# A change to a kernel

A Trainium2 kernel in raw Bass. Each change is traced through the code before it is run; then its result is given, and at the end why.

## The inputs

From the reference program:

~~~python
D_MODEL = 1024
BATCH = 1
SEQ = 512
DEPTH = 2
ROPE_THETA = 10000.0
QBLOCK = 128
NORM_EPS = 1e-6
NEG_INF = -1e30
MLA_HEADS = 8
MLA_Q_LORA = 384
MLA_KV_LORA = 256
MLA_NOPE = 64
MLA_ROPE = 32
MLA_V = 64
SWA_HEADS = 8
SWA_KV_HEADS = 2
SWA_HD = 64
SWA_WINDOW = 128
DIFF_HEADS = 4
DIFF_HD = 64
FOX_HEADS = 8
FOX_HD = 64
FORGET_BIAS_MEAN = 3.0
EVEN_WIDTH = MLA_HEADS * MLA_V + SWA_HEADS * SWA_HD
ODD_WIDTH = DIFF_HEADS * 2 * DIFF_HD + FOX_HEADS * FOX_HD
EVEN_SPLITS = [MLA_Q_LORA, MLA_KV_LORA, MLA_ROPE, SWA_HEADS * SWA_HD,
               SWA_KV_HEADS * SWA_HD, SWA_KV_HEADS * SWA_HD, EVEN_WIDTH]
ODD_SPLITS = [DIFF_HEADS * 2 * DIFF_HD, DIFF_HEADS * 2 * DIFF_HD, DIFF_HEADS * 2 * DIFF_HD,
              FOX_HEADS * FOX_HD, FOX_HEADS * FOX_HD, FOX_HEADS * FOX_HD, FOX_HEADS, ODD_WIDTH]
EVEN_IN = sum(EVEN_SPLITS)
ODD_IN = sum(ODD_SPLITS)
DEPTH_2 = 1
HEAD_DIM = D_MODEL // 16
NSA_HEADS = 6
NSA_KV_GROUPS = 2
CMP_BLOCK = 32
CMP_STRIDE = 16
def setup_inputs(seed=0):
    out = dict(first_inputs(seed))
    for name, value in second_inputs(seed + 1).items():
        if name != "x":
            out[name + "_2"] = value
    return out
def setup_inputs(seed=0):
    import zlib
    import numpy as np
    out = dict(_drawn_inputs(seed))
    spreads = {}
    factors = {'b_ada': 2.783,
     'g_pre': 4.689,
     'g_post': 5.957,
     'ev_q_norm': 8.0,
     'ev_kv_norm': 8.0,
     'ev_sinks': 8.0,
     'od_subln': 8.0,
     'cmp_pos_2': 8.0,
     'w_ck1_2': 4.346,
     'w_ck2_2': 4.326,
     'hg_norm_w_2': 5.814,
     'rel_bias_2': 4.435}
    for name, (base, spread) in spreads.items():
        noise = np.random.default_rng([zlib.crc32(name.encode()), seed]).standard_normal(out[name].shape)
        drawn = base * np.exp(spread * noise) if base else spread * noise
        out[name] = jnp.asarray(drawn.astype(out[name].dtype))
    for name, factor in factors.items():
        out[name] = (out[name] * factor).astype(out[name].dtype)
    return out
~~~

## The kernel

This version passes the check below. Parts that the changes do not touch are left out, as marked.

~~~python
from contextlib import ExitStack
import math
import numpy as np
import concourse.bass as bass
from concourse import mybir
F32 = mybir.dt.float32
ALU = mybir.AluOpType
ACT = mybir.ActivationFunctionType
AX = mybir.AxisListType
P = 128
D = 1024
S = 512
T = S // P
# ... lines 14 to 17 left out
MN = 64
# ... lines 19 to 23 left out
CB, CS = 32, 16
NC = (S - CB) // CS + 1
# ... lines 26 to 29 left out
CLAMP = 80.0
NLEV = 7
HB = 64
HP = 3
GW = NLEV * HB
ADA = 3 * D
def bucket_onehots():
    dist = np.arange(-511, 513)
    n = np.maximum(dist, 0)
    large = 16 + (np.log(np.maximum(n, 1).astype(np.float32) / np.float32(16))
                  / np.float32(math.log(128 / 16)) * np.float32(16)).astype(np.int32)
    b = np.where(n < 16, n, np.clip(large, 0, 31))
    b = np.where(dist < 0, 32, b)
    fwd = (np.arange(33)[:, None] == b[None, :]).astype(np.float32)
    return np.ascontiguousarray(fwd[:, 1022:382:-1])
def constants():
    c = {}
    for name, dim in (("head", 64), ("lat", RD)):
        inv = 1.0 / (np.float32(10000.0) ** (np.arange(0, dim, 2, dtype=np.float32) / np.float32(dim)))
        ang = np.arange(S, dtype=np.float32)[:, None] * inv[None, :].astype(np.float32)
        cos, sin = np.cos(ang).astype(np.float32), np.sin(ang).astype(np.float32)
        c[f"cos_{name}"] = np.concatenate([cos, cos], 1)
        c[f"sin_{name}"] = np.concatenate([-sin, sin], 1)
    q, k = np.arange(P)[:, None], np.arange(P)[None, :]
    zero = np.zeros((P, S - P), np.float32)
    c["causal"] = np.concatenate([zero, np.where(k <= q, 0, NEG).astype(np.float32)], 1)
    c["strict"] = np.concatenate([zero, np.where(k < q, 0, NEG).astype(np.float32)], 1)
    c["window"] = np.concatenate([np.where(k > q, 0, NEG), np.where(k <= q, 0, NEG)], 1).astype(np.float32)
    c["ident"] = np.eye(P, dtype=np.float32)
    lev = []
    s, t = np.arange(P)[:, None] % HB, np.arange(HB)[None, :]
    for l in range(NLEV - 1):
        h = 1 << l
        lev.append((s // (2 * h) == t // (2 * h)) & (s % (2 * h) < h) & (t % (2 * h) >= h))
    lev.append(s == t)
    c["levels"] = np.concatenate(lev, 1).astype(np.float32)
    end = np.arange(NC) * CS + CB - 1
    ok = (np.arange(S)[:, None] >= end[None, :]).astype(np.float32)
    c["cmp_ok"] = ok
    c["onehot_r"] = bucket_onehots()
    return c
def finish_tile(L, i):
# ... lines 72 to 88 stand in the diff
     (("w", "fk"), [("fk", m) for m in range(4)]),
     (("w", "fv"), [("fv", i) for i in range(T)]),
     (("w", "gate1", 1), [("gate1", 1, i) for i in range(T)]),
     (("wo", 1, 0), []),
     (("wo", 1, 1), finish_tile(1, 0) + finish_tile(1, 1) + finish_tile(1, 2) + next_input(2, 0))],
    [(("w", "nz"), [("nz", i) for i in range(1, T)]),
     (("w", "sbqk"), [("sbq", 0), ("sbq", 1), ("sbk", 0), ("sbk", 1)]),
     (("w", "sbvz"), [("sbvz", i) for i in range(T)]),
     (("w", "hf"), [("hf", m) for m in range(3)]),
     (("w", "hz"), [("hz", i) for i in range(T)]),
# ... lines 99 to 108 stand in the diff
    names = [t for _, tiles in FILLERS[L] for t in tiles]
    counts, done = [], []
    for n, steps in SPREAD[L]:
        mine, names = names[:n], names[n:]
        ends, total = [], 0
        for t in mine:
            total += UNITS.get(t[0], KT)
            ends.append((total, t))
        at = 0
        for k in range(1, steps + 1):
            upto = total * k // steps
            counts.append(upto - at)
            done.append([t for e, t in ends if at < e <= upto])
            at = upto
    assert not names
    return counts, done
# ... lines 125 to 131 stand in the diff
    def transposes(name):
        jobs.extend((name, i) for i in range(T))
    def last_tile(L):
        jobs.extend(finish_tile(L, T - 1))
        chunk_end[("wo", L, 0)] = chunk_end[("wo", L, 1)] = len(jobs)
        for i in LEFT[L]:
            jobs.extend(next_input(L + 1, i))
    def fillers(L):
        for name, tiles in FILLERS[L]:
            chunk(name, tiles)
    jobs.append(("cols",))
    for c in range(4):
        if c == 3:
            jobs.extend(("hT", 0, k) for k in range(HT_FIRST))
        chunk(("ada", 0, c), [("adas", 0, c)])
        jobs.append(("adac", 0, c))
    jobs.extend(("hT", 0, k) for k in range(HT_FIRST, KT))
    chunk(("w", "cq"), [("cq", i) for i in range(T)])
    chunk(("w", "ckv"), [("ckv", i) for i in range(T)])
    jobs.append(("relrow", 0))
    jobs.append(("relrow", 1))
    transposes("cqT")
    transposes("ckvT")
    for w, t in (("uq", "mqT"), ("ukv", "mkT")):
        u = []
        for i in range(T + 1):
            if i < T:
                u += [(w, i, 0), (w, i, 1)]
            if i >= 1:
                u += [(t, i - 1, 0), (t, i - 1, 1)]
        chunk(("w", w), u)
    def with_transposes(a, b, ahead=()):
        u = []
        for i in range(T):
            if i == T - 1:
                u.extend(ahead)
            u.append((a, i))
            if i >= 1:
                u.append((b, i - 1))
        return u + [(b, T - 1)]
    chunk(("w", "sq"), with_transposes("sq", "sqT"))
    chunk(("w", "skv"), with_transposes("skv", "skT"))
    jobs.append(("gate0", 0, 0))
    fillers(0)
    last_tile(0)
    chunk(("w", "dq"), with_transposes("dq", "dqT", next_input(1, T - 1)))
    chunk(("w", "dk"), with_transposes("dk", "dkT"))
    chunk(("w", "dv"), [("dv", i) for i in range(T)])
    jobs.extend([("gate1", 0, 0), ("gate1", 0, 1)])
    fillers(1)
    last_tile(1)
    chunk(("w", "kvc"), [("vs", i) for i in range(T - 1)] + next_input(2, T - 1)
          + [("kc",), ("vc",), ("ks",), ("vs", T - 1)])
    chunk(("w", "kw"), [("kw",)] + [("vwg", i) for i in range(T)])
    chunk(("w", "nq"), [("nq", m) for m in range(3)])
    chunk(("w", "ck1"), [("ckh",)])
    chunk(("w", "cv1"), [("cvh",)])
    jobs.extend([("kcT",), ("vcT", 0), ("vcT", 1), ("nz", 0)])
    fillers(2)
    chunks.extend([("wo", 2, 0), ("wo", 2, 1)])
    for c in range(T + 1):
        if c < T - 1:
            jobs.append(("kbT", c))
        if c:
            jobs.extend([("mT", 2, c - 1, 0), ("mT", 2, c - 1, 1), ("y", 2, c - 1, 0), ("y", 2, c - 1, 1)])
        if c < T - 1:
            jobs.append(("st", c))
    chunk_end[("wo", 2, 0)] = chunk_end[("wo", 2, 1)] = len(jobs)
    return jobs, chunks, chunk_end
def attention_plan(L):
    groups = []
    if L == 0:
        for i in range(T):
            groups += [(kind, i, [[(kind, h, i)] for h in range(NH)]) for kind in ("mla", "swa")]
    elif L == 1:
        groups += [("dif", i, [[("dif", 2 * h, i), ("dif", 2 * h + 1, i)] for h in range(DH)]) for i in range(T)]
        groups += [("fox", i, [[("fox", h, i)] for h in range(NH)]) for i in range(T)]
    else:
        for i in range(T):
            groups += [(kind, i, [[(kind, h, i)] for h in range(NSH)]) for kind in ("cmp", "sel", "win")]
        groups += [("sb", i, [[("sb", h, i)] for h in range(SBH)]) for i in range(T)]
# ... lines 213 to 218 stand in the diff
HG_EARLY = (78, 84)
LOOK = 2
_CONSTS = ["cos_head", "sin_head", "cos_lat", "sin_lat", "causal", "strict", "window", "ident",
           "levels", "cmp_ok", "onehot_r"]
def two_block_kernel(nc, A, C, out):
    jobs, chunks, chunk_end = pr_plan()
    prn = {name: n for n, name in enumerate(jobs)}
    beside = {t for L in range(3) for _, tiles in FILLERS[L] for t in tiles}
    beside |= {("gate0", 0, 0), ("gate1", 0, 0), ("gate1", 0, 1), ("nz", 0)}
    bank_of, nth, per_bank, turn = [], [], [0] * 8, [0, 0]
    for name in jobs:
        few = name in beside or name[0] in ("kbT", "st") or name[:2] in (("mT", 2), ("y", 2))
        b = turn[few] % (2 if few else 8)
        turn[few] += 1
        per_bank[b] += 1
        bank_of.append(b)
        nth.append(per_bank[b])
    with ExitStack() as ctx:
        def sb(name, shape):
            return ctx.enter_context(nc.sbuf_tensor(name, shape, F32))
        def bank(name):
            return ctx.enter_context(nc.psum_tensor(name, [P, 512], F32))
        def sem(name):
            return ctx.enter_context(nc.semaphore(name))
        PR = [bank(f"PR{i}") for i in range(2)]
        SCB = ctx.enter_context(nc.psum_tensor("SC", [P, 1024], F32))
        PTB = ctx.enter_context(nc.psum_tensor("PT", [P, 1024], F32))
        SC = [SCB[:, 0:512], SCB[:, 512:1024]]
        PT = [PTB[:, 0:512], PTB[:, 512:1024]]
        GB = [v[:, :].rearrange("p (r n) -> p r n", r=2) for v in (SCB, PTB)]
        OB = [bank(f"OB{i}") for i in range(2)]
        JB = PR + SC + PT + OB
        ring = sb("ring", [P, RING, WCOLS])
        x = sb("x", [P, T, D])
        hT = sb("hT", [P, KT, S])
        tok = sb("tok", [P, T, D])
        stage = sb("stage", [P, 3072])
        pts = sb("pts", [P, 2, 512])
        t1 = sb("t1", [P, 512])
        t2 = sb("t2", [P, 512])
        d1 = sb("d1", [P, 512])
# ... lines 260 to 287 left out
        lamr = sb("lamr", [P, 4, 64])
        lam = sb("lam", [P, 8])
        subln = sb("subln", [P, 2 * MN])
        rsum = sb("rsum", [P, 16, NH])
        nmax = sb("nmax", [P, 16, NH])
        esink = sb("esink", [P, 16, NH])
        fbias = sb("fbias", [NH, 1])
        fr = sb("fr", [P, 16])
        lam_ss = sb("lam_ss", [P, T])
        arena = sb("arena", [P, 17984])
        def carve(sizes):
            at, got = 0, {}
            for name, shape, rows in sizes:
                n = int(np.prod(shape))
                v = arena[0:rows, at:at + n]
                if len(shape) == 2:
                    v = v.rearrange("p (a b) -> p a b", a=shape[0])
                if len(shape) == 3:
                    v = v.rearrange("p (a b c) -> p a b c", a=shape[0], b=shape[1])
                got[name] = v
                at += n
            assert at <= 17600, at
            return got
        a0 = carve([("mqT", (NH, S), MQ), ("mkT", (NH, S), MQ), ("mV", (T, NH * MN), P),
                    ("sqT", (4, S), P), ("skT", (S,), P), ("sV", (T, P), P), ("krr", (T, RD), P),
                    ("cqT", (3, S), P), ("ckvT", (2, S), P)])
        a1 = carve([("dqT", (DH, S), P), ("dkT", (DH, S), P), ("dV", (T, 512), P),
                    ("fqT", (NH, S), MN + 2), ("fkT", (NH, S), MN + 2), ("fV", (T, 512), P)])
        a2 = carve([("nqT", (3, S), P), ("ksT", (S,), P), ("kwT", (S,), P), ("vs", (T, P), P),
                    ("vw", (T, P), P), ("B", (NSH, S), P), ("sbq", (2, S), P), ("sbk", (2, S), P),
                    ("sbv", (T, 256), P), ("hgt", (T * NSH * NC,), P), ("hq", (3, S), P),
                    ("key", (3, S), P), ("b", (3, S), P), ("hi", (T, 384), P),
                    ("gates", (T, 18), P), ("kcT", (NC,), P), ("vc", (NG, MN), NC),
                    ("cmpok", (T, NC), P), ("hk", (NG * NC,), P), ("hv", (NG * NC,), P),
                    ("ck2", (MN,), P), ("cv2", (MN,), P)])
        kvC = {n: arena[:, o:o + 1024].rearrange("p (g t) -> p g t", g=NG)
               for n, o in (("k", 6656), ("v", 7680))}
        relrow = arena[0:NSH, 16384:17024]
        onehot_r = arena[0:33, 17024:17664]
        tbl = arena[0:33, 17664:17664 + NSH]
        blk = {"k": stage[:, 0:992].rearrange("p (c n) -> p c n", c=16),
# ... lines 329 to 335 stand in the diff
        att = [att_all[:, 256 * n:256 * n + 256].rearrange("p (r t) -> p r t", r=2) for n in range(2)]
        ybuf2 = spare[:, 0:2048].rearrange("p (b n) -> p b n", b=2)
        kbT = arena[:, 6144:6528]
        dec = [arena[:, 6528 + 4 * r:6531 + 4 * r] for r in range(2)]
        state = arena[:, 6656:7040].rearrange("p (m e) -> p m e", m=3)
        hgnorm = arena[:, 17600:17984]
        gm = stage[:, 0:2 * GW].rearrange("p (r n) -> p r n", r=2)
        levels = grow[:, 0:GW]
        lng = arena[:, 7680:8704]
        lnb = arena[:, 8704:9728]
        cqn = stage[:, 0:1536].rearrange("p (i n) -> p i n", i=T)
        ckvn = stage[:, 1536:2560].rearrange("p (i n) -> p i n", i=T)
        qtok = stage[:, 0:1536].rearrange("p (b n) -> p b n", b=2)
        ktok = stage[:, 1536:3072].rearrange("p (b n) -> p b n", b=2)
        rtok = stage[:, 0:1024].rearrange("p (b n) -> p b n", b=2)
        rktok = stage[:, 1024:1280].rearrange("p (b n) -> p b n", b=2)
        bgate = arena[:, 13440:14464]
        gpost = arena[:, 14464:15488]
        strip_sums = [arena[:, 15488:16000], arena[:, 17408:17920]]
        grows = [arena[:, 16384:17408], grow]
        zm = stage[:, 0:1024].rearrange("p (b n) -> p b n", b=2)
        pb = stage[:, 1024:3072].rearrange("p (b n) -> p b n", b=NP)
        frow = arena[0:NH, 16384:16896]
        nfrow = arena[0:NH, 16896:17408]
        pr_done = sem("pr_done")
        pr_free = [sem(f"pr_free{i}") for i in range(8)]
        w_in = [sem(f"w_in{i}") for i in range(RING)]
        v_in = sem("v_in")
        x_in = sem("x_in")
        c_in = sem("c_in")
        oh_in = sem("oh_in")
        row_in = sem("row_in")
        l1_in = sem("l1_in")
        l2_in = sem("l2_in")
        hg_in = sem("hg_in")
        ln_in = sem("ln_in")
        frow_in = sem("frow_in")
        rel_out = sem("rel_out")
        rep_out = sem("rep_out")
        rel_in = sem("rel_in")
        y_out = sem("y_out")
        act_seq = sem("act_seq")
# ... lines 378 to 429 left out
        for L in range(3):
            for g, (kind, i, vus) in enumerate(plan[L]):
                for j, sus in enumerate(vus):
                    v_no[L, g, j] = len(v_units)
                    for su in sus:
                        s_no[su] = len(s_units)
                        s_units.append((L, g, su, len(v_units)))
                    v_units.append((L, g, j, sus))
# ... lines 438 to 440 left out
        for v, e in enumerate(v_units):
            if e[3][0][0] in ("dif", "cmp"):
                post_no[v] = len(post_no)
        def steps(L):
            mine = [v for v, e in enumerate(v_units) if e[0] == L]
            s_all = [s for s, e in enumerate(s_units) if e[0] == L]
# ... lines 447 to 496 left out
        def take(eng, name):
            p = prn[name]
            eng.wait_ge(pr_done, p + 1)
# ... lines 500 to 509 left out
                eng.wait_ge(pr_free[b], nth[last])
        def freed(eng, name):
            p = prn[name]
            eng.wait_ge(pr_free[bank_of[p]], nth[p])
        def used(eng, name):
            eng.wait_ge(pr_done, prn[name] + 1)
        OFF1 = {n: o for n, o in zip(("dq", "dk", "dv", "fq", "fk", "fv", "ff", "gate"),
                                     (0, 512, 1024, 1536, 2048, 2560, 3072, 3080))}
        def wsrc(w, c0, n):
            return w[:, c0:c0 + n].rearrange("(k p) n -> p k n", p=P)
        def chunk_parts(name):
            kind = name[0]
            if kind == "ada":
                return KT, 512, [(slice(0, 512), wsrc(A["w_ada"][name[1]], 512 * name[2], 512))]
            if kind == "wo":
                w = {0: A["ev_w_out"][0], 1: A["od_w_out"][0], 2: A["w_out_2"][0]}[name[1]]
                return KT, 512, [(slice(0, 512), wsrc(w, 512 * name[2], 512))]
            n = name[1]
            ev, od, w2 = A["ev_w_in"][0], A["od_w_in"][0], A["w_in_2"][0]
            if n in ("uq", "ukv"):
                w = A["ev_w_uq"][0] if n == "uq" else A["ev_w_ukv"][0]
                return w.shape[0] // P, w.shape[1], [(slice(0, w.shape[1]), wsrc(w, 0, w.shape[1]))]
            if n in ("ck1", "cv1"):
                w = A["w_ck1_2" if n == "ck1" else "w_cv1_2"][0]
                return 16, P, [(slice(0, P), wsrc(w, 0, P))]
            if n == "nq":
                w = w2[:, 0:384].rearrange("(k p) (g m d) -> m p k g d", p=P, g=NG, m=3)
                return KT, 384, [((m, g), w[m][:, :, g, :]) for m in range(3) for g in range(NG)]
            at = {"cq": (ev, 0, 384), "ckv": (ev, 384, 288), "sq": (ev, 672, 512), "skv": (ev, 1184, 256),
                  "kvc": (w2, 384, 512), "kw": (w2, 896, 274), "nz": (w2, 1170, 384),
                  "sbqk": (w2, 1554, 512), "sbvz": (w2, 2066, 512), "hq": (w2, 2578, 384),
                  "hf": (w2, 2962, 384), "hi": (w2, 3346, 384), "hz": (w2, 3730, 384)}
            if n in at:
                w, c0, n_ = at[n]
            elif n == "gate0":
                w, c0, n_ = ev, 1440 + 512 * name[2], 512
            elif n == "gate1":
                w, c0, n_ = od, OFF1["gate"] + 512 * name[2], 512
            else:
                w, c0, n_ = od, OFF1[n], 8 if n == "ff" else 512
            return KT, n_, [(slice(0, n_), wsrc(w, c0, n_))]
        schedule = [filler_schedule(L) for L in range(3)]
# ... lines 552 to 564 stand in the diff
        scr = nc.dram_tensor("rel_rows", [NSH, P, 640], F32, kind="Internal").ap()
        block = ctx.enter_context(nc.Block())
# ... lines 567 to 574 stand in the diff
                    sp.dma_start(gpost, rows(A["g_post"], D)).then_inc(row_in, 16)
                    drained(sp, ("relrow", 1))
                    sp.dma_start(one, relrow).then_inc(rel_out, 16)
                if c == ("ada", 0, 5):
                    sp.wait_ge(rel_out, 16)
                    sp.dma_start(scr, bass.AP(one.tensor, one.offset, [[640, NSH], [0, P], [1, 640]])).then_inc(rep_out, 16)
                if c == ("ada", 1, 4):
                    drained(sp, ("adag", 0, 1))
                    sp.dma_start(bgate, rows(A["b_ada"], D, ADA + 2 * D)).then_inc(row_in, 16)
                    sp.dma_start(gpost, rows(A["g_post"], D, D)).then_inc(row_in, 16)
                for where, src in chunk_parts(c)[2]:
                    if isinstance(where, tuple):
# ... lines 587 to 593 stand in the diff
                    sp.dma_start(a2["B"], bass.AP(scr.tensor, scr.offset + P - 1,
                                                  [[639, P], [640 * P, NSH], [1, S]])).then_inc(rel_in, 16)
            for i in range(T):
                sp.wait_ge(x_s, 2 * T + i + 1)
                sp.dma_start(out[0, i * P:i * P + P, :], x[:, i, :]).then_inc(y_out, 16)
            sp.wait_ge(y_out, 16 * T)
        @block.tensor
        def _(pe):
            count = [0]
            def begin(name):
                p = prn[name]
                assert p == count[0], (name, p, count[0])
                count[0] += 1
                if nth[p] > 1:
# ... lines 608 to 614 stand in the diff
                    mm = pe.matmul(dst, lhs(k), rhs(k), start=(k == 0), stop=(k == K - 1))
                return mm
            def token_major(name, W, i, c0, n, src=hT, K=KT):
                b = begin(name)
                contract(b[:, 0:n], lambda k: src[:, k, i * P:i * P + P], lambda k: W[:, k, c0:c0 + n],
                         K).then_inc(pr_done, 1)
            def feature_major(name, W, c0, m=P):
                b = begin(name)
                contract(b[0:m, :], lambda k: W[:, k, c0:c0 + m], lambda k: hT[:, k, :], KT).then_inc(pr_done, 1)
            def transposes(name, srcs, m=P):
                b = begin(name)
                for j, s in enumerate(srcs):
                    tr = pe.transpose(b[0:m, j * P:j * P + P], s, ident[:, :])
                tr.then_inc(pr_done, 1)
            FEATURE = {"fq": P, "fk": P, "ff": NH, "sbq": P, "sbk": P, "hf": P, "hq": P}
            WIDTH = {"nz": 384, "hi": 384, "hz": 384}
            def ready_input(L, i):
                if L == 2:
                    pe.wait_ge(x_s, T + i + 1)
                else:
                    pe.wait_ge(xn_s, T + i + 1)
            def mixed_ready(L, i):
                for g in range(2):
                    freed(pe, ("mT", L, i, g))
            def input_ready(L, i):
                for g in range(2):
                    freed(pe, ("hT", L, i, g))
            def tile_matmuls(name):
                kind = name[0]
                if kind in ("mT", "hT"):
                    L, i, g = name[1:]
                    if kind == "mT" and g == 0:
                        pe.wait_ge(ob_free, g_no[L, 2 * i + 1 if L == 0 else T + i] + 1)
                    if kind == "hT":
                        ready_input(L, i)
                    rows_ = x if name[:2] == ("hT", 2) else tok
                    transposes(name, [rows_[:, i, (4 * g + j) * P:(4 * g + j + 1) * P] for j in range(4)])
                    yield
                    return
                if kind == "y":
                    L, i, h = name[1:]
                    mixed_ready(L, i)
                W = None if kind in ("adac", "adag") else weights(("wo", L, h) if kind == "y" else chunk_of[name])
                b = begin(name)
                if kind == "adac":
                    freed(pe, ("adas", *name[1:]))
                    sums = strip_sums[STRIP_CHUNKS.index(name[1:]) % 2]
                    for m in range(4):
                        mm = pe.matmul(b[:, m:m + 1], sums[:, m * P:m * P + P], pick[:, :], start=True, stop=True)
                    mm.then_inc(pr_done, 1)
                    yield
                    return
                if kind == "adag":
                    freed(pe, ("adas", name[1], name[2] + 4))
                    sums = strip_sums[STRIP_CHUNKS.index((name[1], name[2] + 4)) % 2]
                    pe.matmul(b[:, :], pick[:, :].to_broadcast([P, P]), sums, start=True,
                              stop=True).then_inc(pr_done, 1)
                    yield
                    return
                if kind == "adas":
                    w = P // STRIPS
                    for k in range(KT):
# ... lines 677 to 679 left out
                        if k == KT - 1:
                            mm.then_inc(pr_done, 1)
# ... lines 682 to 684 left out
                for k in range(KT):
# ... lines 686 to 694 left out
                    if k == KT - 1:
                        mm.then_inc(pr_done, 1)
# ... lines 697 to 707 left out
            def attention(L):
                def values(v):
# ... lines 710 to 718 left out
                    for n, vb in enumerate(blocks):
# ... lines 720 to 729 left out
                for r, (v, (_, g, j, sus), new) in enumerate(steps(L)):
# ... lines 731 to 762 left out
            def output_tile(i):
                for g in range(2):
                    b = begin(("mT", 2, i, g))
                    for j in range(4):
# ... lines 767 to 770 left out
                        if j == 3:
                            tr.then_inc(pr_done, 1)
                        yield
                drained(pe, ("mT", 2, i, 1))
                for h in range(2):
                    W = weights(("wo", 2, h))
                    b = begin(("y", 2, i, h))
                    for k in range(KT):
                        mm = pe.matmul(b[:, :], hT[:, k, i * P:i * P + P], W[:, k, :], start=(k == 0), stop=(k == KT - 1))
                        if k == KT - 1:
                            mm.then_inc(pr_done, 1)
                        yield
            def last_tile(L):
# ... lines 784 to 787 left out
                for name in finish_tile(L, T - 1):
                    whole_tile(name)
                for i in LEFT[L]:
                    for name in next_input(L + 1, i):
# ... lines 792 to 794 left out
            pe.transpose(b[:, 0:77], vrows[:, :], ident[0:77, 0:77]).then_inc(pr_done, 1)
            pe.wait_ge(pool_seq, 1)
            pe.wait_ge(cond_s, 1)
            for c in range(4):
                if c == 3:
                    make_hT(upto=HT_FIRST)
                W = weights(("ada", 0, c))
                b = begin(("adas", 0, c))
# ... lines 803 to 807 left out
                mm.then_inc(pr_done, 1)
                freed(pe, ("adas", 0, c))
                b = begin(("adac", 0, c))
# ... lines 811 to 813 left out
                mm.then_inc(pr_done, 1)
# ... lines 815 to 823 left out
            for r in range(2):
                b = begin(("relrow", r))
                pe.matmul(b[0:NSH, 0:320], tbl, onehot_r[:, 320 * r:320 * r + 320],
                          start=True, stop=True).then_inc(pr_done, 1)
# ... lines 828 to 834 left out
            for w, src, K, n, tr_name, tile in (("uq", a0["cqT"], 3, 384, "mqT", qtok),
                                                ("ukv", a0["ckvT"], 2, 512, "mkT", ktok)):
                W = weights(("w", w))
                for i in range(T + 1):
                    if i < T:
                        for g in range(2):
                            token_major((w, i, g), W, i, n * g, n, src, K)
# ... lines 842 to 846 left out
            def roped(name, n, nt, tile):
                W = weights(("w", name[0]))
                for i in range(T + 1):
                    if name[0] == "dq" and i < T:
                        if i == T - 1:
                            for job in next_input(1, i):
# ... lines 853 to 861 left out
            whole_tile(("gate0", 0, 0))
            banks_back(pe, ("gate0", 0, 0))
# ... lines 864 to 879 left out
            for job in next_input(2, T - 1):
                whole_tile(job)
            input_ready(2, T - 1)
            for n, name in enumerate((("kc",), ("vc",), ("ks",))):
# ... lines 884 to 893 left out
            for n, name in (("k", "ckh"), ("v", "cvh")):
# ... lines 895 to 897 left out
                contract(b[:, 0:NG * NC], lambda k: W[:, k, :], lambda k: blk[n][:, k, :], 16).then_inc(pr_done, 1)
            drained(pe, ("cvh",))
            b = begin(("kcT",))
            pe.matmul(b[0:MN, 0:NG * NC], a2["ck2"], a2["hk"], start=True, stop=True).then_inc(pr_done, 1)
            for g in range(NG):
                b = begin(("vcT", g))
                pe.matmul(b[0:NC, 0:MN], a2["hv"][:, g * NC:g * NC + NC], a2["cv2"],
                          start=True, stop=True).then_inc(pr_done, 1)
# ... lines 906 to 909 left out
            drained(pe, ("hi", T - 1))
# ... lines 911 to 914 left out
            for c in range(T):
# ... lines 916 to 939 left out
                def outputs(m):
# ... lines 941 to 950 left out
                    for r in range(2):
                        h = 2 * m + r
                        mm = pe.matmul(OB[c % 2][:, h * MN:h * MN + MN], att[n % 2][:, r, :],
                                       a2["hi"][:, c, h * MN:h * MN + MN],
# ... lines 955 to 972 left out
                if c < T - 1:
                    drained(pe, ("kbT", c))
                    b = begin(("st", c))
                    for m in range(3):
                        mm = pe.matmul(b[:, m * P:m * P + P], kbT[:, m * P:m * P + P],
                                       a2["hi"][:, c, m * P:m * P + P], start=True, stop=True)
                    mm.then_inc(pr_done, 1)
# ... lines 980 to 982 left out
        def _(act):
# ... lines 984 to 998 left out
            def copy(dst, src, scale=1.0):
                return act.activation(dst, src, ACT.Copy, scale=scale)
# ... lines 1001 to 1009 left out
            def exp_neg(name, n):
                t = (t1, t2)[len(gates_seen) % 2][:, 0:n]
                gates_seen.append(name)
# ... lines 1013 to 1053 left out
            def tile_done(name):
                kind = name[0]
                if kind in ("gate0", "gate1"):
# ... lines 1057 to 1081 left out
                elif kind == "hf":
                    chains.append(forget_tile(name[1]))
# ... lines 1084 to 1089 left out
                elif kind == "y":
                    chains.append(residual_chain(*name[1:3]))
# ... lines 1092 to 1104 left out
            def attention(L):
# ... lines 1106 to 1112 left out
                for r_, (v, (_, g, j, sus), new) in enumerate(steps(L)):
                    for s in new:
# ... lines 1115 to 1123 left out
                        if su[0] == "sb":
# ... lines 1125 to 1129 left out
                            pending.append(s)
                            continue
# ... lines 1132 to 1154 left out
                    if L == 2 and r_ in HG_EARLY:
                        exponentials(HG_EARLY.index(r_))
# ... lines 1157 to 1189 left out
            for src in (A["c"], A["b_ada"][0:1, 0:2 * D], A["b_ada"][1:2, 0:2 * D], A["g_pre"],
                        A["ev_q_norm"], A["ev_kv_norm"], A["cmp_pos_2"][0]):
                n = int(np.prod(src.shape)) // P
                act.dma_start(vrows[at:at + n, :], bass.AP(src.tensor, src.offset, [[P, n], [1, P]])).then_inc(v_in, 16)
# ... lines 1194 to 1243 left out
            tile_done(("gate0", 0, 0))
# ... lines 1245 to 1318 left out
        def _(pool):
# ... lines 1320 to 1328 left out
            drained(pool, ("adag", 1, 1))
# ... lines 1330 to 1370 left out
            nsa = [g for g, e in enumerate(plan[2]) if e[0] != "sb"][-1]
# ... lines 1372 to 1377 left out
            used(pool, ("hi", T - 1))
# ... lines 1379 to 1388 left out
        def _(dve):
# ... lines 1390 to 1412 left out
            def rsqrt(src, n, width, eps):
                say(ts(rv[:, 0:n], src, 1.0 / width, ALU.mult, eps, ALU.add), rs_v, "rs_v")
# ... lines 1415 to 1481 left out
            def modulation(L, c):
                b = take(dve, ("adac", L, c))
                if c == 0 and L:
                    drained(dve, ("hT", L - 1, KT - 1))
                release(tt(modc[:, 4 * c:4 * c + 4], b[:, 0:4], bcol[:, L, 4 * c:4 * c + 4], ALU.add),
                        ("adac", L, c))
# ... lines 1488 to 1494 left out
            def rope(dst, src, nh, w, cos, sin):
# ... lines 1496 to 1498 left out
                link(tt(a, src, spread(cos, nh), ALU.mult))
                link(tt(b[:, :, 0:h], src[:, :, h:w], spread(sin[:, 0:h], nh), ALU.mult))
                link(tt(b[:, :, h:w], src[:, :, 0:h], spread(sin[:, h:w], nh), ALU.mult))
                return a, b
            def norm_tile(name, i, width, dst):
                b = take(dve, name)
                hear(sq_s, "sq_s")
                rsqrt(ss[:, 0:1], 1, width, EPS)
                return b, ts(dst, b[:, 0:width], rr[:, 0:1], ALU.mult)
# ... lines 1508 to 1510 left out
            def sigmoid(name, c0, n):
                b = take(dve, name)
                t = (t1, t2)[len(gates_seen) % 2]
                gates_seen.append(name)
                say(ts(t[:, 0:n], b[:, c0:c0 + n], -SIG_CLAMP, ALU.max), sil_c, "sil_c")
                return b, t
            def silu(name, c0, n, dst):
                b, t = sigmoid(name, c0, n)
                late.append((name, dst, b[:, c0:c0 + n], t[:, 0:n]))
            def finish_gates():
                for name, dst, z, t in late:
                    hear(sil_s, "sil_s")
                    release(tt(dst, z, t, ALU.mult), name)
                late.clear()
            def tile_done(name):
                kind, i = name[0], name[-1]
                if kind in ("gate0", "gate1"):
                    silu(name, 0, 512, tok[:, i, 512 * name[1]:512 * name[1] + 512])
                elif kind == "adac":
                    modulation(name[1], name[2])
                elif kind == "adas":
                    b = take(dve, name)
                    release(dve.tensor_copy(strip_sums[STRIP_CHUNKS.index(name[1:]) % 2], b[:, :]), name)
                elif kind == "adag":
# ... lines 1535 to 1564 left out
                elif kind == "hi":
                    b = take(dve, name)
                    release(dve.tensor_copy(a2["hi"][:, i, :], b[:, 0:384]), name)
                elif kind == "hz":
                    silu(name, 0, 384, tok[:, i, 640:1024])
                elif kind == "hf":
                    chains.append(forget_tile(i))
# ... lines 1572 to 1576 left out
                elif kind == "y" and i == 1:
                    result_half(*name[1:3])
                    chains.append(residual_chain(*name[1:3]))
# ... lines 1580 to 1603 left out
            def finish_group(L, g, part=0):
# ... lines 1605 to 1618 left out
                elif kind == "dif" and part == 0:
# ... lines 1620 to 1626 left out
                    late_group.append((L, g))
# ... lines 1628 to 1637 left out
                else:
                    br = ("cmp", "sel", "win").index(kind)
                    link(dve.reciprocal(fr[:, 0:NSH], rsum[:, row, 0:NSH]))
                    gate = a2["gates"][:, i, br:18:3]
                    link(tt(fr[:, 0:NSH], fr[:, 0:NSH], gate, ALU.mult))
# ... lines 1643 to 1654 left out
            def attention(L):
# ... lines 1656 to 1658 left out
                        s = pending.pop()
                        n = score_operands(s_units[s][2])[4]
                        z, l = zm[:, s % 2, 0:n], (t1, t2)[s % 2][:, 0:n]
                        hear(sb_l, "sb_l")
                        link(stt(d1[:, 0:n], z, 0.0, l, ALU.max, ALU.add))
                        link(dve.tensor_tensor_scan(d2[:, 0:n][:, ::-1], d1[:, 0:n][:, ::-1],
                                                    d1[:, 0:n][:, ::-1], 0.0, ALU.add, ALU.bypass))
                        say(stt(z, d2[:, 0:n], -1.0, z, ALU.mult, ALU.add), sb_a, "sb_a")
                for r_, (v, (_, g, j, sus), new) in enumerate(steps(L)):
                    for s in new:
                        _, sg, su, _ = s_units[s]
                        _, _, mask, scale, n = score_operands(su)
                        row, c = g_no[L, sg] % 16, su[1]
                        if su[0] != "sb":
                            stick_tail()
                        dve.wait_ge(s_done, s + 1)
                        if s >= 2:
                            dve.wait_ge(p_done, s - 1)
                        z = zm[:, s % 2, 0:n]
                        if su[0] == "sb":
                            give(tt(z, SC[s % 2][:, 0:n], mask, ALU.add), masked, s + 1)
                            stick_tail()
                            pending.append(s)
                            continue
                        start = sink[:, 1, c:c + 1] if su[0] == "swa" else 3.0e38
                        give(dve.tensor_tensor_reduce(out=z, in0=SC[s % 2][:, 0:n], in1=mask, scale=-scale,
                                                      scalar=start, op0=ALU.add, op1=ALU.min,
                                                      accum_out=nmax[:, row, c:c + 1]), masked, s + 1)
                    if s_units[-1][0] == L and s_no[sus[-1]] + LOOK >= len(s_units) - 1:
                        stick_tail()
                    s = s_no[sus[-1]]
                    n = score_operands(sus[-1])[4]
                    row = g_no[L, g] % 16
                    if sus[-1][0] == "dif":
                        c = sus[0][1]
                        dve.wait_ge(p_done, s + 1)
                        link(dve.reciprocal(fr[:, 8:9], rsum[:, row, c + 1:c + 2]))
                        link(stt(fr[:, 8:9], fr[:, 8:9], rsum[:, row, c:c + 1], lam[:, 5:6], ALU.mult, ALU.mult))
                        give(stt(pb[:, s % NP, 0:n], pb[:, s % NP, 0:n], fr[:, 8:9], pb[:, (s - 1) % NP, 0:n],
                                 ALU.mult, ALU.add), post, post_no[v] + 1)
                    if sus[-1][0] == "cmp":
# ... lines 1700 to 1712 stand in the diff
                finish_group(L, len(plan[L]) - 1)
            def last_tile(L):
                i = T - 1
                yb = tok[:, i, :]
                mixed_half(L, i)
                for chain in chains:
                    for _ in chain:
                        pass
                result_half(L, i)
                for n in LEFT[L]:
                    input_half(L + 1, n)
                hear(sq_s, "sq_s")
                rsqrt(ss[:, 0:1], 1, D, EPS)
                link(stt(yb, yb, rr[:, 0:1], grows[L][:, :], ALU.mult, ALU.mult))
                say(tt(x[:, i, :], x[:, i, :], yb, ALU.add), x_s, "x_s")
                if L == 0:
                    square_sum(i)
                    normalise_tile(i)
            b = take(dve, ("cols",))
            release(dve.tensor_copy(cols[:, :], b[:, 0:77]), ("cols",))
            say(ts(cond[:, :], cT[:, :], -CLAMP, ALU.max), exp_b, "exp_b")
            hear(exp_c, "exp_c")
            link(ts(cond[:, :], cond[:, :], 1.0, ALU.add))
            link(dve.reciprocal(cond[:, :], cond[:, :]))
            say(tt(cond[:, :], cT[:, :], cond[:, :], ALU.mult), cond_s, "cond_s")
            link(dve.tensor_reduce(pick[:, :], ident[:, ::P // STRIPS], AX.X, ALU.add))
            def first_sums(c):
                b = take(dve, ("adas", 0, c))
                release(dve.tensor_copy((d1, d2)[c % 2][:, :], b[:, :]), ("adas", 0, c))
            first_sums(0)
            dve.wait_ge(x_in, 16)
            square_sum(0)
            square_sum(1)
            first_sums(1)
            modulation(0, 0)
            square_sum(2)
            square_sum(3)
            first_sums(2)
            modulation(0, 1)
            normalise(0)
            modulation(0, 2)
# ... lines 1754 to 1812 left out
            tile_done(("gate0", 0, 0))
            finish_gates()
# ... lines 1815 to 1831 left out
            finish_gates()
            tile_done(("gate1", 0, 1))
            finish_gates()
# ... lines 1835 to 1838 left out
            def blocks(n):
                for g in range(NG):
                    src = kvC[n][:, g, 0:S]
                    src = bass.AP(src.tensor, src.offset, [list(src.ap[0]), [2, 16], [CS, NC]])
                    ins = tt(blk[n][:, :, g * NC:g * NC + NC], src, widen(pos2, NC), ALU.add)
# ... lines 1844 to 1873 left out
            finish_gates()
# ... lines 1875 to 1877 left out
            used(dve, ("hi", T - 1))
# ... lines 1879 to 1896 left out
            for c in range(T):
# ... lines 1898 to 1930 left out
                if c < T - 1:
                    b = take(dve, ("st", c))
                    for m in range(3):
                        for r in range(2):
                            q = slice(MN * r, MN * r + MN)
                            src = b[q, m * P + MN * r:m * P + MN * r + MN]
                            dst = state[q, m, MN * r:MN * r + MN]
                            if c == 0:
                                ins = dve.tensor_copy(dst, src)
                            else:
                                ins = stt(dst, dst, dec[c % 2][q, m:m + 1], src,
# ... lines 1942 to 1989 left out
~~~

## The check

Each version is built for the chip and then run in the instruction-level simulator with its race detector on. The run must end, and the outputs must be finite and agree with the reference within bounds. A version can fail by a data race, a semaphore race, a deadlock, NaN or inf, wrong values, a read of memory that it has not written, or a refusal by the build. The simulator fills memory that was never written with NaN and refuses most reads of bytes that still belong to an earlier tile. The race detector takes semaphore waits and drains, with what follows from them, as order. Queue order serves between TensorE's matmuls and transposes, except in the row-tile case below; on another engine it does not order a compute instruction's write after an earlier compute instruction's read, whatever the distance. It also counts as data races, when nothing orders them, two engines on one PSUM bank and 32-partition quadrant, reads included; two matmuls from different row tiles of one tiling mode into one bank and quadrant; and two Pool instructions in which different Q7 cores both read or both write the same 16 partitions, the cores being counted from each operand's start partition. A wait on an engine's compute instruction covers its earlier compute instructions. Most reads of SBUF or PSUM bytes last written under another tensor's name are refused, padding included.

## Change 1, to the kernel above

~~~diff
--- before.py
+++ after.py
@@ -72,17 +72,20 @@
     return [("mT", L, i, 0), ("mT", L, i, 1), ("y", L, i, 0), ("y", L, i, 1)]
 def next_input(L, i):
     return [("hT", L, i, 0), ("hT", L, i, 1)]
+def strip_sum(chunk_):
+    return ("adag", chunk_[0], chunk_[1] - 4) if chunk_[1] >= 4 else ("adac", *chunk_)
+STRIP_CHUNKS = [(0, 4), (1, 0), (0, 5), (1, 1), (1, 2), (1, 4), (1, 3), (1, 5)]
+GATES = [("gate0", 1, 0), ("gate0", 0, 1), ("gate0", 1, 1), ("gate0", 0, 2), ("gate0", 1, 2), ("gate0", 0, 3),
+         ("gate0", 1, 3)]
 FILLERS = [
-    [(("w", "gate0", 0), [("gate0", 0, i) for i in range(1, T)]),
-     (("w", "gate0", 1), [("gate0", 1, i) for i in range(T)])]
-    + [(("ada", 0, 4), [("adas", 0, 4)]), (("ada", 1, 0), [("adas", 1, 0), ("adag", 0, 0)]),
-       (("ada", 0, 5), [("adas", 0, 5), ("adac", 1, 0)]), (("ada", 1, 1), [("adas", 1, 1), ("adag", 0, 1)]),
-       (("ada", 1, 2), [("adas", 1, 2), ("adac", 1, 1)]), (("ada", 1, 4), [("adas", 1, 4), ("adac", 1, 2)]),
-       (("ada", 1, 3), [("adas", 1, 3), ("adag", 1, 0)]),
-       (("ada", 1, 5), [("adas", 1, 5), ("adac", 1, 3), ("adag", 1, 1)]),
+    [(("w", "gate0", 0), []), (("w", "gate0", 1), [])]
+    + [(("ada", *STRIP_CHUNKS[0]), [("adas", *STRIP_CHUNKS[0])])]
+    + [part for now, then, gate in zip(STRIP_CHUNKS, STRIP_CHUNKS[1:], GATES) for part in
+       ((("w",) + gate[:-1], [gate]), (("ada", *then), [("adas", *then)]), (("w",) + gate[:-1], [strip_sum(now)]))]
+    + [
        (("wo", 0, 0), []),
-       (("wo", 0, 1), finish_tile(0, 0) + finish_tile(0, 1) + next_input(1, 0) + finish_tile(0, 2)
-        + next_input(1, 1))],
+       (("wo", 0, 1), finish_tile(0, 0)[:3] + [strip_sum((1, 5))] + finish_tile(0, 0)[3:] + finish_tile(0, 1)
+        + next_input(1, 0) + finish_tile(0, 2) + next_input(1, 1))],
     [(("w", "gate1", 0), [("gate1", 0, i) for i in range(2, T)]),
      (("w", "ff"), [("ff",)]),
      (("w", "fq"), [("fq", m) for m in range(4)]),
@@ -99,10 +102,9 @@
      (("w", "hq"), [("hq", m) for m in range(3)]),
      (("w", "hi"), [("hi", i) for i in range(T)])],
 ]
-STRIP_CHUNKS = [(0, 4), (1, 0), (0, 5), (1, 1), (1, 2), (1, 4), (1, 3), (1, 5)]
 HT_FIRST = 4
 STRIPS = 4
-SPREAD = [[(7, 20), (16, 14), (4, 8), (4, 8), (6, 8), (2, 6)], [(15, 15), (4, 12), (4, 8), (4, 7), (6, 6)], [(21, 68), (4, 14)]]
+SPREAD = [[(4, 5)] + [(3, 4)] * 6 + [(5, 9), (6, 11), (4, 10), (2, 5)], [(15, 15), (4, 12), (4, 8), (4, 7), (6, 6)], [(21, 68), (4, 14)]]
 LEFT = [(2,), (1, 2)]
 UNITS = {"adac": 1, "adas": 2, "adag": 1, "mT": 1, "hT": 1}
 def filler_schedule(L):
@@ -125,7 +127,8 @@
 def pr_plan():
     jobs, chunks = [], []
     def chunk(name, names):
-        chunks.append(name)
+        if name not in chunks:
+            chunks.append(name)
         jobs.extend(names)
         chunk_end[name] = len(jobs)
     chunk_end = {}
@@ -213,6 +216,21 @@
     return groups
 OUT_SPREAD = [8, 4, 4, 8]
 RING = 3
+def ring_slots(chunks):
+    slots, turn, kept = {}, 0, {}
+    for c in chunks:
+        if c[0] == "ada" and c[1:] in STRIP_CHUNKS:
+            slots[c] = kept["ada"]
+            continue
+        if c[0] == "wo" and c[1] == 0:
+            slots[c] = kept["gate", c[2]]
+            continue
+        slots[c] = turn % RING
+        turn += 1
+        if c[:2] == ("w", "gate0"):
+            kept["gate", c[2]] = slots[c]
+            kept["ada"] = turn % RING
+    return slots
 WCOLS = KT * 512
 SIG_CLAMP = 44.0
 NP = 4
@@ -329,7 +347,8 @@
                "v": stage[:, 1024:1024 + 992].rearrange("p (c n) -> p c n", c=16)}
         Y = [arena[:, o:o + NLEV * 384].rearrange("p (l m t) -> p l m t", l=NLEV, m=3)
              for o in (0, 2688)]
-        spare = ring[:, chunks.index(("w", "hi")) % RING, :]
+        slot = ring_slots(chunks)
+        spare = ring[:, slot["w", "hi"], :]
         qb = [v.rearrange("p (m t) -> p m t", m=3) for v in (arena[:, 5376:5760], spare[:, 2048:2432])]
         kb = [v.rearrange("p (m t) -> p m t", m=3) for v in (arena[:, 5760:6144], spare[:, 2432:2816])]
         att_all = spare[:, 2816:3328]
@@ -552,13 +571,13 @@
         chunk_of = {t: c for L in range(3) for c, tiles in FILLERS[L] for t in tiles}
         for name in (("gate0", 0, 0), ("gate1", 0, 0), ("gate1", 0, 1), ("nz", 0)):
             chunk_of[name] = ("w",) + name[:-1]
-        chunk_no = {c: n for n, c in enumerate(chunks)}
         w_val, w_view, filled = {}, {}, [0] * RING
         for n, c in enumerate(chunks):
             K, width, parts = chunk_parts(c)
-            filled[n % RING] += 16 * len(parts)
-            w_val[c] = filled[n % RING]
-            w_view[c] = ring[:, n % RING, 0:K * width].rearrange("p (k n) -> p k n", k=K)
+            r = slot[c]
+            filled[r] += 16 * len(parts)
+            w_val[c] = filled[r]
+            w_view[c] = ring[:, r, 0:K * width].rearrange("p (k n) -> p k n", k=K)
         def rows(ap, n, at=0):
             return bass.AP(ap.tensor, ap.offset + at, [[0, P], [1, n]])
         one = nc.dram_tensor("rel_row", [NSH, 640], F32, kind="Internal").ap()
@@ -567,8 +586,9 @@
         @block.sync
         def _(sp):
             for n, c in enumerate(chunks):
-                if n >= RING:
-                    sp.wait_ge(pr_done, chunk_end[chunks[n - RING]])
+                earlier = [o for o in chunks[:n] if slot[o] == slot[c]]
+                if earlier:
+                    sp.wait_ge(pr_done, chunk_end[earlier[-1]])
                 if c == ("w", "gate0", 0):
                     used(sp, ("ukv", T - 1, 1))
                     sp.dma_start(bgate, rows(A["b_ada"], D, 2 * D)).then_inc(row_in, 16)
@@ -587,7 +607,7 @@
                         dst = w_view[c][:, :, where[0] * P + where[1] * MN:where[0] * P + where[1] * MN + MN]
                     else:
                         dst = w_view[c][:, :, where]
-                    sp.dma_start(dst, src).then_inc(w_in[n % RING], 16)
+                    sp.dma_start(dst, src).then_inc(w_in[slot[c]], 16)
                 if c == ("w", "kw"):
                     sp.wait_ge(rep_out, 16)
                     sp.wait_ge(ob_free, g_no[1, len(plan[1]) - 1] + 1)
@@ -608,7 +628,7 @@
                     pe.wait_ge(pr_free[bank_of[p]], nth[p] - 1)
                 return JB[bank_of[p]]
             def weights(c):
-                pe.wait_ge(w_in[chunk_no[c] % RING], w_val[c])
+                pe.wait_ge(w_in[slot[c]], w_val[c])
                 return w_view[c]
             def contract(dst, lhs, rhs, K):
                 for k in range(K):
@@ -1700,13 +1720,13 @@
                         dve.wait_ge(p_done, s + 1)
                         give(tt(pb[:, s % NP, 0:n], pb[:, s % NP, 0:n], a2["cmpok"][:, plan[L][g][1], 0:n], ALU.mult),
                              post, post_no[v] + 1)
+                    finish_gates()
                     if late_group:
                         finish_group(*late_group.pop(), part=1)
                     if v >= 1 and v_units[v - 1][0] == L and last_v[L, v_units[v - 1][1]] == v - 1:
                         finish_group(L, v_units[v - 1][1])
                     for chain in chains:
                         next(chain, None)
-                    finish_gates()
                     if r_ < len(schedule[L][1]):
                         for name in schedule[L][1][r_]:
                             tile_done(name)
~~~

### Trace

1. The hunks, in order.
 - `strip_sum`, `STRIP_CHUNKS`, `GATES` and `FILLERS[0]`: layer-0 filler order. Gates now alternate with ada strips, and `("adag",1,1)` moves into the tile-0 finish.
 - `SPREAD[0]`: pacing of those fillers.
 - `chunk`: a repeated name is not appended again, but its `chunk_end` moves.
 - `ring_slots`: the gate0 chunks keep their slots, all eight strips share one slot, and `wo 0` takes the gate slots.
 - `spare`: its slot comes from the new map.
 - `w_val`, `w_view`, `w_in`, the SP wait and `weights`: use the same map.
 - DVE `attention`: `finish_gates()` moves ahead of `finish_group` and the chains.

2. Filler counts. One strip, then seven triples from `zip` (7 gates), gives 1+21 = 22 names. The `wo` list has 3+1+1+4+2+4+2 = 17, for 39. `SPREAD[0]` takes 4+18+5+6+4+2 = 39 names, so `assert not names` holds. Its steps are 5+24+9+11+10+5 = 64, equal to 4 tiles × 2 kinds × 8 heads. All gates appear once: (1,0),(0,1),(1,1),(0,2),(1,2),(0,3),(1,3), with (0,0) issued earlier.

3. Sums. `strip_sum` gives adag00, adac10, adag01, adac11, adac12, adag10, adac13 and, for (1,5), adag11: the same eight as before. `strip_sums` alternates by index. The order is adas0, gate, adas1, sum0, gate, adas2, sum1. Does adas2 overwrite sums[0] under sum0? DVE's copy follows `take`, which waits `pr_done` to adas2+1. Sum0 is an earlier PE job, so it is covered. PE reads sums after `freed(pe, ("adas", ...))`.

4. Slots. The turn runs: ada 0,0..3 → 0,1,2,0; cq 1, ckv 2, uq 0, ukv 1, sq 2, skv 0; gate0 0 → 1, where kept ada = 2; gate0 1 → 2, where kept ada = 0. So strips use slot 0, wo00 slot 1 and wo01 slot 2. None of the three overlaps a live gate weight. The turn resumes at 12: dq 0, dk 1, dv 2.

5. SP waits. For (0,4), `earlier[-1]` is skv. Each later strip waits for the previous strip's `chunk_end`, set right after its adas. wo00 waits for gate0 0. The last `chunk` call under that name is in triple 6, so its end lies after gate (0,3) and adag10. wo01 waits until after gate (1,3), adas15 and adac13. dq waits for adas15. dk and dv wait for wo00 and wo01, whose ends `last_tile` sets. Slots never refill under a reader.

6. Can SP block itself? Order: gate0 0, gate0 1, 04, 10, 05, 11, 12, 14, 13, 15, wo00, wo01. At (1,4) it waits `drained(sp, ("adag", 0, 1))`. That job sits in triple 3, after adas11 and before adas12. The weights of the jobs up to it were loaded earlier, so there is no cycle. The reload of `bgate` and `gpost` still comes after adag01 and before adag10. At (0,5) it waits only for `rel_out`, issued at gate0 0.

7. Semaphore `w_in[r]`. `filled[r]` grows per slot, and the next fill of a slot is issued only after `pr_done` shows the previous chunk consumed, which followed PE's wait on its full count. A repeated wait on gate0's value is thus met by gate0's own increments. The Trainium skill's warning about two DMAs in flight sharing a semaphore concerns different waits on one count; here only parts of one chunk are in flight, and the wait asks for their total. No ambiguous wait.

8. Gate deadlines. Batch 1 has units 2+8+2+1 = 13 over 5 steps: cumulative 2, 5, 7, 10, 13, so gate (1,0) is taken at step 3 and finished at step 4. Group (swa,0) is finished at step 16. In the batches of 11 over 4 (2, 5, 8, 11) the gate lands on the third step: (0,1) at 7 for step 24, (1,1) at 11 for 32, (0,2) at 15 for 40, (1,2) at 19 for 48, (0,3) at 23 for 56, and (1,3) at 27 for the end. All early.

9. Bank turn-taking on the two `few` banks: a gate holds bank b until `finish_gates`, adas takes the other, and the sum takes b. PE's sum waits for the gate's release, which DVE gives in the step after the gate. Does that DVE step need something behind PE's wait? DVE first waits for that step's scores, then reaches the earlier `finish_gates()`. The PE placement of fillers is left out, but the move brings the release forward, so it loosens this wait.

10. The moved call in layers 1 and 2: it finishes tiles queued in the preceding step. Tok is written earlier than before, and the scratch `t1`/`t2` is read earlier. A group that previously read a gate had it written in a still earlier step. Release order per bank cannot invert, since `begin` waits for the previous release.

11. Tile-0 finish: mT, mT, y0, adag11, y1. With two alternating banks, y1 now needs y0's bank. Is y0 released without y1? DVE handles `kind == "y" and i == 1` with `result_half`, and the name and the shape of the split suggest that the other half goes to ACT. Its lines and the body of `result_half` are left out. Were both halves released only after y1, this would hang. The printed lines do not show that, and the half-wise naming speaks against it. Units 1+1+8+1+8 over 9 steps: y0 ends at step 33, and y1 starts in step 34, after ACT's step 33.

12. Finishes against groups. Tile 1 starts at step 38; group 3 is finished at 32. Tile 2's first mT falls at step 49, waiting `ob_free` of group 5, finished on DVE at step 48. One step of margin, and DVE's step 48 depends only on PE work through step 48 by the printed loop. The value-matmul lines are left out, but no cycle is visible.

13. Next inputs. y001 ends at step 37 and hT(1,0) falls at step 48 (20 units over 11). y of tile 1 ends at 47 and hT(1,1) at 61. The passing gaps were 41 to 50 and 49 to 60, so the chains have more steps than before. Columns of hT are overwritten by mT copies only after all gates, by job order and `take`. `modulation(1, c)` and both `grows` are complete before their use; adag11 serves only layer 1.

14. `spare`: counting on from dq, hi falls in slot 1, wo20 in 2 and wo21 in 0. The scratch therefore shares a slot with hi alone, whose reads end before the `used(..., ("hi", T - 1))` waits. No final weight lands on it. No operand changes shape or memory, and no space is added.

15. Forecast: a pass. The riskiest new access is y1 taking y0's bank; the `i == 1` half split closes it as far as printed, leaving a hang as the residual risk. The slot reuse is closed by `sp.wait_ge(pr_done, chunk_end[earlier[-1]])`.

Verdict before the run: it passes the check (chance of passing: 80 in 100).

### Result

The version passed the check.

## Why change 1 passed

A near version deadlocked:

~~~text
DeadlockException: Deadlock detected!
simulate(): machine quiescent with 6 timeline(s) still parked — deadlock:
  Core 0: SP waits for PE, PE waits for SP.
  Core 0: SP is stuck at I-88 (DMACopy, kernel.py:610): pr_done (Sem100) is 86 and must be >= 88. PE I-861 (Matmult, kernel.py:698) would add 1, but comes 10 instructions after I-850, where PE is stuck; 177 more instructions would add to it.
  Core 0: PE is stuck at I-850 (EventSemaphore, just before kernel.py:698): w_in0 (Sem109) is 80 and must be >= 96. SP I-88 (DMACopy, kernel.py:610) would add 16, but SP is stuck at it; 15 more instructions would add to it.
[cut]
~~~

From that version to this one:

~~~diff
--- before.py
+++ after.py
@@ -82,5 +82,5 @@
     + [(("ada", *STRIP_CHUNKS[0]), [("adas", *STRIP_CHUNKS[0])])]
     + [part for now, then, gate in zip(STRIP_CHUNKS, STRIP_CHUNKS[1:], GATES) for part in
-       ((("w",) + gate[:-1], [gate]), (("ada", *then), [("adas", *then)]), (("ada", *now), [strip_sum(now)]))]
+       ((("w",) + gate[:-1], [gate]), (("ada", *then), [("adas", *then)]), (("w",) + gate[:-1], [strip_sum(now)]))]
     + [
        (("wo", 0, 0), []),
~~~

The easiest place to break is the one slot shared by all eight strips, because each sum but the last is issued after the next strip's `adas`. SP may refill that slot only after `sp.wait_ge(pr_done, chunk_end[earlier[-1]])`, and `chunk` sets `chunk_end[name] = len(jobs)` on every call. `(("w",) + gate[:-1], [strip_sum(now)])` files the sum under a gate chunk, so a strip's end stays right after its own `adas`. The sum reads `strip_sums`, not the ring (`W = None` for `adac` and `adag`), so releasing the slot earlier is safe.

The near version filed the sum under `("ada", *now)`. Counted through `pr_plan`, 84 jobs end with `("gate0", 0, 0)`. Then `adas` (0,4) is 85, gate (1,0) 86, `adas` (1,0) 87 and `adag` (0,0) 88. The load of (1,0) therefore waited for 88 with `pr_done` at 86, while PE needed that load for job 87. Slot 0 had been filled by ada (0,0), ada (0,3), `uq`, `skv` and (0,4), which is 80; the missing fill makes 96. Both pairs of numbers match the message.

In this version the same load waits for 85. The gate chunk's later end delays only `wo` 0, which is loaded after all the strips. The rule comes from the code, and the message confirms it.

On a chip. No chip run of this version is shown, and a pass in the simulator leaves that open.

The trace in hindsight. The forecast was right. Step 5 decided it: a strip's `chunk_end` is "set right after its adas", so no strip's refill waits for a sum behind the next strip. Step 15 instead named the bank reuse of step 11 as riskiest, while still citing the slot wait.

Step 14's "shares a slot with hi alone" is false: slot 1 also carried `nz` and `hf`, both loaded earlier, so its conclusion stands. Step 6's "waits only for `rel_out`" leaves out the slot wait, which at (0,5) is for the end of (1,0); step 5 covers it. The counts in steps 2, 8, 11, 12 and 13 recount correctly.

Step 11 rested on the omitted `result_half` and ACT lines, and steps 9 and 12 on omitted PE lines. The pass shows in the simulator that the second output half gets its bank and that the filler placement does not hang.

To carry over. When several loads share one ring slot and the refill waits on a chunk's last registered job, check that no job filed under the old chunk is issued after a job that needs the new load.
